# Causal masks applied by 256-column float32r matmuls, and value products contracted over all 128 partitions

A Trainium2 kernel in Tile, reviewed for correctness before it was run.

## The reference

~~~python
import math
import jax, jax.numpy as jnp
from jax import lax
import numpy as np
D_MODEL = 2048
BATCH = 1
SEQ = 512
DEPTH = 1
N_META = 16
BLOCK_Q = 128
SB_HEADS = 8
SB_HEAD_DIM = 128
SB_WIDTH = SB_HEADS * SB_HEAD_DIM
DIFF_HEADS = 8
DIFF_QK_DIM = 64
DIFF_V_DIM = 2 * DIFF_QK_DIM
DIFF_QK_WIDTH = DIFF_HEADS * 2 * DIFF_QK_DIM
DIFF_WIDTH = DIFF_HEADS * DIFF_V_DIM
MIX_WIDTH = SB_WIDTH + DIFF_WIDTH
IN_SIZES = (SB_WIDTH, SB_WIDTH, SB_WIDTH, SB_WIDTH,
            DIFF_QK_WIDTH, DIFF_QK_WIDTH, DIFF_WIDTH, DIFF_WIDTH)
IN_WIDTH = 4 * SB_WIDTH + 2 * DIFF_QK_WIDTH + 2 * DIFF_WIDTH
ROPE_THETA = 500000.0
ROT_DIM = DIFF_QK_DIM // 4
RMS_EPS = 1e-6
SUBLN_EPS = 1e-5
kernel_name = "hybrid_stickbreak_diffattn_layer"
def rms_norm(x, w, eps=RMS_EPS):
    xf = x.astype(jnp.float32)
    y = xf * lax.rsqrt(jnp.mean(xf * xf, axis=-1, keepdims=True) + eps)
    return (y * w.astype(jnp.float32)).astype(x.dtype)
def lambda_init_for(layer):
    return 0.8 - 0.6 * math.exp(-0.3 * layer)
def partial_rope(x, cos, sin):
    half = ROT_DIM // 2
    c = cos[None, :, None, None, :]
    s = sin[None, :, None, None, :]
    x1 = x[..., :half]
    x2 = x[..., half:ROT_DIM]
    return jnp.concatenate([x1 * c - x2 * s, x2 * c + x1 * s, x[..., ROT_DIM:]], axis=-1)
def stick_breaking_block(q, k, v, q_pos, k_pos):
    z = jnp.einsum('bhqd,bhkd->bhqk', q, k) / math.sqrt(q.shape[-1])
    mask = k_pos[None, :] < q_pos[:, None]
    log_beta = jax.nn.log_sigmoid(z)
    log_keep = jnp.where(mask, jax.nn.log_sigmoid(-z), 0.0)
    tail = lax.cumsum(log_keep, axis=3, reverse=True) - log_keep
    a = jnp.where(mask, jnp.exp(log_beta + tail), 0.0)
    return jnp.einsum('bhqk,bhkd->bhqd', a, v)
def diff_attention_block(q, k, v, lam, q_pos, k_pos):
    s = jnp.einsum('bhcqd,bhckd->bhcqk', q, k) / math.sqrt(q.shape[-1])
    mask = k_pos[None, :] <= q_pos[:, None]
    p = jax.nn.softmax(jnp.where(mask, s, -jnp.inf), axis=-1)
    w = p[:, :, 0] - lam * p[:, :, 1]
    return jnp.einsum('bhqk,bhkd->bhqd', w, v)
def setup_inputs(seed: int = 0) -> dict:
    key = jax.random.key(seed)
    ks = jax.random.split(key, 13)
    f32 = jnp.float32
    x = jax.random.normal(ks[0], (BATCH, SEQ, D_MODEL), f32)
    meta = jax.random.normal(ks[1], (N_META, D_MODEL), f32)
    norm_w = 1.0 + 0.02 * jax.random.normal(ks[2], (DEPTH, D_MODEL), f32)
    w_in = jax.random.normal(ks[3], (DEPTH, D_MODEL, IN_WIDTH), f32) * D_MODEL ** -0.5
    q_norm_w = 1.0 + 0.02 * jax.random.normal(ks[4], (DEPTH, DIFF_QK_DIM), f32)
    k_norm_w = 1.0 + 0.02 * jax.random.normal(ks[5], (DEPTH, DIFF_QK_DIM), f32)
    lambda_q1 = 0.1 * jax.random.normal(ks[6], (DEPTH, DIFF_QK_DIM), f32)
    lambda_k1 = 0.1 * jax.random.normal(ks[7], (DEPTH, DIFF_QK_DIM), f32)
    lambda_q2 = 0.1 * jax.random.normal(ks[8], (DEPTH, DIFF_QK_DIM), f32)
    lambda_k2 = 0.1 * jax.random.normal(ks[9], (DEPTH, DIFF_QK_DIM), f32)
    subln_w = 1.0 + 0.02 * jax.random.normal(ks[10], (DEPTH, DIFF_V_DIM), f32)
    w_out = jax.random.normal(ks[11], (DEPTH, MIX_WIDTH, D_MODEL), f32) * MIX_WIDTH ** -0.5
    return {"x": x, "meta": meta, "norm_w": norm_w, "w_in": w_in,
            "q_norm_w": q_norm_w, "k_norm_w": k_norm_w,
            "lambda_q1": lambda_q1, "lambda_k1": lambda_k1,
            "lambda_q2": lambda_q2, "lambda_k2": lambda_k2,
            "subln_w": subln_w, "w_out": w_out}
def reference(x, meta, norm_w, w_in, q_norm_w, k_norm_w, lambda_q1, lambda_k1,
              lambda_q2, lambda_k2, subln_w, w_out):
    f32 = jnp.float32
    b, seq = x.shape[0], x.shape[1]
    h = jnp.concatenate(
        [jnp.broadcast_to(meta[None].astype(x.dtype), (b, N_META, D_MODEL)), x], axis=1)
    t_all = h.shape[1]
    pos = jnp.arange(t_all, dtype=f32)
    inv_freq = ROPE_THETA ** (-jnp.arange(0, ROT_DIM, 2, dtype=f32) / ROT_DIM)
    ang = pos[:, None] * inv_freq[None, :]
    cos, sin = jnp.cos(ang), jnp.sin(ang)
    split_at = list(np.cumsum(IN_SIZES)[:-1])
    real_blocks = [(N_META + i * BLOCK_Q, N_META + (i + 1) * BLOCK_Q)
                   for i in range(seq // BLOCK_Q)]
    for l in range(DEPTH):
        last = l == DEPTH - 1
        q_start = N_META if last else 0
        blocks = ([] if last else [(0, N_META)]) + real_blocks
        lam_init = lambda_init_for(l)
        u = rms_norm(h, norm_w[l])
        proj = jnp.einsum('btd,de->bte', u, w_in[l])
        sb_q, sb_k, sb_v, sb_g, df_q, df_k, df_v, df_g = jnp.split(proj, split_at, axis=-1)
        def heads(t, n, d):
            return t.reshape(b, t.shape[1], n, d).transpose(0, 2, 1, 3).astype(f32)
        sbq = heads(sb_q[:, q_start:], SB_HEADS, SB_HEAD_DIM)
        sbk = heads(sb_k, SB_HEADS, SB_HEAD_DIM)
        sbv = heads(sb_v, SB_HEADS, SB_HEAD_DIM)
        dq = df_q.reshape(b, t_all, DIFF_HEADS, 2, DIFF_QK_DIM).astype(f32)
        dk = df_k.reshape(b, t_all, DIFF_HEADS, 2, DIFF_QK_DIM).astype(f32)
        dq = partial_rope(rms_norm(dq, q_norm_w[l]), cos, sin).transpose(0, 2, 3, 1, 4)
        dk = partial_rope(rms_norm(dk, k_norm_w[l]), cos, sin).transpose(0, 2, 3, 1, 4)
        dq = dq[:, :, :, q_start:]
        dv = heads(df_v, DIFF_HEADS, DIFF_V_DIM)
        lam = (jnp.exp(jnp.sum(lambda_q1[l].astype(f32) * lambda_k1[l].astype(f32)))
               - jnp.exp(jnp.sum(lambda_q2[l].astype(f32) * lambda_k2[l].astype(f32)))
               + lam_init)
        sb_outs, df_outs = [], []
        for (a, e) in blocks:
            q_pos = jnp.arange(a, e)
            k_pos = jnp.arange(e)
            qa, qe = a - q_start, e - q_start
            sb_outs.append(stick_breaking_block(
                sbq[:, :, qa:qe], sbk[:, :, :e], sbv[:, :, :e], q_pos, k_pos))
            df_outs.append(diff_attention_block(
                dq[:, :, :, qa:qe], dk[:, :, :, :e], dv[:, :, :e], lam, q_pos, k_pos))
        t_q = t_all - q_start
        sb_o = jnp.concatenate(sb_outs, axis=2).transpose(0, 2, 1, 3).reshape(b, t_q, SB_WIDTH)
        df_o = jnp.concatenate(df_outs, axis=2).transpose(0, 2, 1, 3)
        df_o = (rms_norm(df_o, subln_w[l], SUBLN_EPS) * (1.0 - lam_init)).reshape(b, t_q, DIFF_WIDTH)
        mixed = jnp.concatenate(
            [sb_o * jax.nn.silu(sb_g[:, q_start:].astype(f32)),
             df_o * jax.nn.silu(df_g[:, q_start:].astype(f32))], axis=-1).astype(h.dtype)
        y = jnp.einsum('bte,ed->btd', mixed, w_out[l])
        h = jnp.concatenate([h[:, :q_start], h[:, q_start:] + y], axis=1)
    return h[:, N_META:]
_drawn_inputs = setup_inputs
def setup_inputs(seed=0):
    import zlib
    import numpy as np
    out = dict(_drawn_inputs(seed))
    spreads = {}
    factors = {'norm_w': 3.761,
     'q_norm_w': 8.0,
     'k_norm_w': 8.0,
     'lambda_q1': 6.971,
     'lambda_k2': 8.0,
     'subln_w': 22.897}
    for name, (base, spread) in spreads.items():
        noise = np.random.default_rng([zlib.crc32(name.encode()), seed]).standard_normal(out[name].shape)
        drawn = base * np.exp(spread * noise) if base else spread * noise
        out[name] = __import__('jax').numpy.asarray(drawn.astype(out[name].dtype))
    for name, factor in factors.items():
        out[name] = (out[name] * factor).astype(out[name].dtype)
    return out
~~~

## The kernel before

This version passed the check below.

~~~python
import math
from contextlib import ExitStack
import numpy as np
import concourse.bacc as bacc
import concourse.bass as bass
import concourse.tile as tile
from concourse import mybir
from concourse.bass_utils import run_bass_kernel_spmd
F32 = mybir.dt.float32
F32R = mybir.dt.float32r
BF16 = mybir.dt.bfloat16
AF = mybir.ActivationFunctionType
ALU = mybir.AluOpType
AX = mybir.AxisListType
P = 128
META = 16
SEQ = 512
T = META + SEQ
QH = SEQ // 2
MH = META // 2
TH = QH + MH
KT = 16
NH = 8
NB = SEQ // P
NKB = 5
H = KT // 2
HO = H - 1
PACE = 0.218
NP = KT - 2 * HO
EPS = 1e-6
SUB_EPS = 1e-5
NEG = -1.0e30
SB_SCALE = 1.0 / math.sqrt(128.0)
DF_SCALE = 1.0 / 8.0
LAM_INIT = 0.8 - 0.6 * math.exp(-0.3 * 0)
C_ID, C_MSB, C_MDF, C_BLK, C_ONE = 0, 128, 256, 384, 512
C_COS = 640
C_SIN = C_COS + T
C_COL = C_SIN + T
C_N = C_COL + 8
M_NW, M_QW, M_KW, M_SW, M_LAM = 0, 16, 17, 18, 19
M_N = 19 + 256
SHUF = [(j + 8) if j < 8 else (j - 8) if j < 16 else j for j in range(32)]
B11, B21, B22, T1, T3, T4, T2 = range(7)
STEPS = (("a", "a11", B11), ("d", "s1", T1), ("b", "a12", B21), ("a", "s2", T2),
         ("c", "a22", T4), ("a", "s3", T3), ("e", "s4", B22))
def pairs():
    o = []
    for h in range(NH - 1):
        o += [("d_kv", h, 40 + h, 48 + h), ("d_qg", h, 32 + h, 56 + h)]
        o += [("s_kv", h, 8 + h, 16 + h), ("s_qg", h, h, 24 + h)]
    h = NH - 1
    o += [("d_kv", h, 40 + h, 48 + h), ("qq", h, 32 + h, h), ("s_kv", h, 8 + h, 16 + h), ("gg", h, 56 + h, 24 + h)]
    return o
def out_pairs():
    return [("o", 2 * i, 2 * i, 2 * i + 1) for i in range(8)]
def mix_order():
    return [e for h in range(NH) for e in (8 + h, h)]
def build(nc, tc, ctx, hT, win, wout, wpl, xT, prm, cst, out):
    V, S, G, PE = nc.vector, nc.scalar, nc.gpsimd, nc.tensor
    hp = tc.high_priority
    cp = ctx.enter_context(tc.tile_pool(name="cp", bufs=1))
    up = ctx.enter_context(tc.tile_pool(name="up", bufs=1))
    wp = ctx.enter_context(tc.tile_pool(name="wp", bufs=1))
    ap_ = ctx.enter_context(tc.tile_pool(name="ap", bufs=1))
    ww = ctx.enter_context(tc.tile_pool(name="ww", bufs=1))
    sp = ctx.enter_context(tc.tile_pool(name="sp", bufs=1))
    pp = ctx.enter_context(tc.tile_pool(name="pp", bufs=2, space=bass.MemoryType.PSUM))
    dp = ctx.enter_context(tc.tile_pool(name="dp", bufs=1, space=bass.MemoryType.DRAM))
    def ps_at(name):
        return pp.tile([P, 1024], F32, tag="at", name=name)
    def ps_pj(name):
        return pp.tile([P, 512], F32, tag="pj", name=name, bufs=4)
    def st_tile(name):
        return ww.tile([P, T], F32, tag="st", name=name, bufs=5)
    def w1_tile(name, dt=F32):
        return ww.tile([P, T], dt, tag="w1", name=name, bufs=2)
    def w3_tile(name, dt=F32):
        return ww.tile([P, T], dt, tag="w3", name=name, bufs=2)
    def sh_tile(name):
        return ww.tile([P, T], F32, tag="sh", name=name)
    half = lambda t: t.rearrange("p (c n) -> p c n", c=2)
    def place(t, c, q):
        return [(t[:, META + c * QH:META + (c + 1) * QH], slice(0, QH))] + (
            [] if q else [(t[:, c * MH:(c + 1) * MH], slice(QH, TH))])
    half_ps = lambda t: t.rearrange("p (c n) -> p c n", c=2)[:, :, :TH]
    def split(hi, lo, src, E=V):
        S.activation(hi, src, AF.Copy)
        E.tensor_tensor(lo, src, hi.bitcast(F32), op=ALU.subtract)
    nc.scalar.preload_act_table_set("natural_log_exp_and_others")
    pr = cp.tile([P, M_LAM], F32, name="pr")
    nc.scalar.dma_start(pr, prm[:, :M_LAM])
    plan = pairs() + out_pairs()
    last_in = len(pairs()) - 1
    raw = {}
    wops = {}
    QUADS = ("a11", "a21", "a22", "a12")
    LOADS = ("a21", "a11", "a12", "a22")
    LOADS_OUT = ("a11", "a22", "a21", "a12")
    def depth(s):
        return H if s <= last_in else HO
    def units(s):
        return slice(0, 4), slice(4, depth(s))
    def w_load(s, which):
        o = s - last_in - 1
        if which == "pl":
            t = (cos_t, sin_t)[s % 2][:, :2 * NP * P].rearrange("p (k n) -> p k n", n=P)
            nc.sync.dma_start(t, wpl[o])
        else:
            t = wp.tile([P, H, P], F32, tag="wr", name=f"wr{s}{which}", bufs=6)[:, :depth(s)]
            if s > 0:
                nc.sync.dma_start(t, w_dram(s, which))
        raw[s, which] = t
    def w_dram(s, which):
        o = s - last_in - 1
        return (win[s] if o < 0 else wout[o])[QUADS.index(which)]
    SUMS = {"s1": ("a21", "a22"), "s2": ("a21", "a11"), "s4": ("a21", "a12"), "s3": ("a11", "a21")}
    NEXT = {"s1": "s2", "s2": "s4", "a11": "s3"}
    OUT_SUMS = {"s1": ("a21", "a21", "a22", ALU.add), "s2": ("a11", "a21", "a11", ALU.add),
                "s3": ("a21", "a11", "a22", ALU.subtract), "s4": ("a12", "a12", "a11", ALU.add)}
    def w_add(s, which):
        place, more = SUMS[which]
        nc.gpsimd.dma_start(raw[s, place], w_dram(s, more), accum_op=ALU.add)
    def w_loads(s):
        order = QUADS if s == 1 else LOADS
        for which in () if s == len(plan) else order if s <= last_in else (*LOADS_OUT, "pl"):
            w_load(s, which)
            if which == "a21" and 1 < s <= last_in:
                w_add(s, "s1")
    def w_split(src, nm, spare=None):
        n = src.shape[1]
        if spare:
            hi, lo = (pool.tile([P, 4, P], F32R, tag=tag, name=nm + tag)[:, :n] for pool, tag in spare)
        else:
            hi = wp.tile([P, 4, P], F32R, tag="wh", name=nm + "_h", bufs=4)[:, :n]
            lo = wp.tile([P, 4, P], F32R, tag="wl", name=nm + "_l", bufs=4)[:, :n]
        split(hi, lo, src)
        return hi, lo
    def w_halves(s, u, *which):
        v = units(s)[u]
        if s == 0:
            ts = [raw[s, x][:, v] for x in which]
        else:
            t = wp.tile([P, 2, 4, P], F32, tag="wr", name=f"wr{s}{which[0]}{u}", bufs=6)
            ts = [t[:, j, :v.stop - v.start] for j in range(2)]
        for t, x in zip(ts, which):
            nc.sync.dma_start(t, (win[s] if s == 0 else wout[0])[QUADS.index(x)][:, v])
            raw[s, x, u] = t
    def w_half(s, which, u, spare=None):
        v = units(s)[u]
        src = raw[s, which][:, v] if s == 1 else raw[s, which, u]
        with hp(offset=600):
            wops.setdefault((s, which), []).append((v, *w_split(src, f"w{s}{which}{v.start}", spare)))
    def w_prep(s, which):
        sums = SUMS if s <= last_in else OUT_SUMS
        src = raw[s, sums[which][0] if which in sums else which]
        for v in (slice(0, 2 * NP),) if which == "pl" else units(s):
            if s > last_in and which in OUT_SUMS:
                o, x, y, op = OUT_SUMS[which]
                with hp(offset=600):
                    G.tensor_tensor(raw[s, o][:, v], raw[s, x][:, v], raw[s, y][:, v], op=op)
            with hp(offset=600):
                wops.setdefault((s, which), []).append((v, *w_split(src[:, v], f"w{s}{which}{v.start}")))
        if s <= last_in and which in NEXT:
            with hp(offset=600):
                w_add(s, NEXT[which])
    def preps():
        for s in range(1, len(plan)):
            if s == last_in + 1:
                continue
            while (s, "a22") not in raw or (s, "a12") not in raw:
                yield
            if s == 1:
                for quads, _ in ROWS:
                    for u in range(2):
                        for which in quads:
                            w_half(s, which, u)
                            yield
                continue
            for which in ("a11", "s1", "a12", "pl", "s2", "a22", "s3", "s4"):
                if which == "pl" and s <= last_in:
                    continue
                w_prep(s, which)
                yield
    ahead = preps()
    ut = [tuple(up.tile([P, 7, TH], F32R, name=f"ut{x}{k}") for x in "hl") for k in range(H)]
    us = [tuple(t.rearrange("p a n -> p (a n)")[:, k * T:(k + 1) * T] for t in ut[HO]) for k in range(NP)]
    def combine(k, x, y, n, E, L=V):
        hl = [t[:, :, :n] for t in ut[k]]
        xs, ys = half(x), half(y)
        E.tensor_tensor(xs[:, 0], xs[:, 0], xs[:, 1], op=ALU.add)
        E.tensor_tensor(xs[:, 1], xs[:, 1], ys[:, 1], op=ALU.subtract)
        split(*(t[:, T1:T3 + 1] for t in hl), xs)
        E.tensor_tensor(ys[:, 1], ys[:, 1], xs[:, 0], op=ALU.subtract)
        E.tensor_tensor(ys[:, 0], ys[:, 0], ys[:, 1], op=ALU.add)
        split(*(t[:, T4:T2 + 1] for t in hl), ys, L)
    def mm(o, w, u, start, stop, more=False):
        PE.matmul(o, w[0], u[0], start=start, stop=False, skip_group_check=more)
        PE.matmul(o, w[0], u[1], start=False, stop=False, skip_group_check=more)
        PE.matmul(o, w[1], u[0], start=False, stop=stop, skip_group_check=more)
    ROWS = ((("a11", "a21"), slice(B11, T2 + 1, T2)), (("a12", "a22"), slice(B21, B22 + 1)))
    def direct(s, k, row, banks, start, stop):
        quads, where = ROWS[row]
        for e, which in enumerate(quads):
            v, *w = wops[s, which][k // 4]
            for c in range(2):
                o = banks[e][c]
                mm(o, [x[:, k - v.start] for x in w], [x[:, where][:, c, :o.shape[1]] for x in ut[k]], start, stop)
    nw = lambda k: pr[:, M_NW + k:M_NW + k + 1]
    ones_in = cp.tile([P, P], F32, name="ident")
    V.memset(ones_in, 1.0 / 2048.0)
    cos_t = cp.tile([P, T], F32, name="cos_t")
    sin_t = cp.tile([P, T], F32, name="sin_t")
    rstd = cp.tile([P, T], F32, name="rstd")
    ps = ps_at("ps_ms")
    msv = half_ps(ps)
    hts = []
    for pool, tag, n in ((ww, "st", 5), (ww, "w1", 2), (ww, "w3", 2), (ww, "sh", 1), (sp, "vh", 1), (sp, "vl", 1)):
        hts += [pool.tile([P, T], F32, tag=tag, name=f"h_{tag}{j}", bufs=n) for j in range(n)]
    for pool, tag in ((sp, "sdk"), (ap_, "a")):
        t = pool.tile([P, 3, T], F32, tag=tag, name="h_" + tag)
        hts += [t[:, j] for j in range(3)]
    order_h = [k + j for k in range(H) for j in (0, H)]
    ht = dict(zip(order_h, hts))
    for which in QUADS:
        w_load(0, which)
    def h_loads(*ks):
        for k in ks:
            nc.sync.dma_start(ht[k], hT[k])
    h_loads(0)
    w_halves(0, 0, "a11", "a21")
    h_loads(H)
    w_halves(0, 0, "a12", "a22")
    h_loads(*order_h[2:6])
    w_halves(0, 1, "a11", "a21", "a12", "a22")
    h_loads(*order_h[6:])
    w_loads(1)
    pj0 = [[ps_pj(f"pj0{e}{c}")[:, :TH] for c in range(2)] for e in range(2)]
    spare = {"a11": ((sp, "dq0"), (sp, "dq1")), "a21": ((ap_, "ath0"), (ap_, "atl0"))}
    for j, k in enumerate(order_h):
        row, k_ = divmod(k, H)
        quads, where = ROWS[row]
        if k_ in (0, 4):
            for which in quads:
                w_half(0, which, k_ // 4, spare.get(which) if k_ else None)
        hi, lo = (t[:, where] for t in ut[k_])
        x = ht[k]
        t = (cos_t, sin_t, rstd, hts[KT])[j % 4]
        S.activation(t, x, AF.Square)
        S.activation(x, x, AF.Copy, scale=nw(k))
        S.activation(hi, half(x), AF.Copy)
        V.tensor_tensor(lo, half(x), hi.bitcast(F32), op=ALU.subtract)
        direct(0, k_, row, pj0, j == 0, j == KT - 1)
        for c in range(2):
            PE.matmul(msv[:, c], ones_in, t[:, c * TH:(c + 1) * TH], start=(j == 0), stop=(j == KT - 1))
        if row:
            combine(k_, ht[k_], x, TH, (G, G, V, G, V, V, G, G)[k_])
    for _ in range(4):
        next(ahead)
    ident = ones_in
    nc.sync.dma_start(ident, cst[:, C_ID:C_ID + P])
    cols = cp.tile([P, 8], F32, name="cols")
    nc.sync.dma_start(cols, cst[:, C_COL:C_COL + 8])
    nc.sync.dma_start(cos_t, cst[:, C_COS:C_COS + T])
    nc.sync.dma_start(sin_t, cst[:, C_SIN:C_SIN + T])
    blk64, e0, one128 = cols[:, 0:2], cols[:, 2:3], cols[:, 4:6]
    stage = st_tile("stage")[:, :512]
    nc.sync.dma_start(stage, cst[:, P:640])
    idb = cp.tile([P, P], BF16, name="idb")
    V.tensor_copy(idb, ident)
    msb = cp.tile([P, P], BF16, name="msb")
    V.tensor_copy(msb, stage[:, C_MSB - P:C_MSB])
    mdf = cp.tile([P, P], BF16, name="mdf")
    V.tensor_copy(mdf, stage[:, C_MDF - P:C_MDF])
    ones = cp.tile([P, 8], F32, name="ones")
    one = [ones[:, j:j + 1] for j in range(4)].pop
    ones_t = one()
    V.memset(ones_t, 1.0)
    mhalf = cp.tile([P, 2 * NKB], F32, name="mhalf")
    V.memset(mhalf, -0.5)
    t = w1_tile("rin_t")
    ms = w3_tile("rin_ms")
    for c in range(2):
        for dst, sl in place(ms, c, False):
            V.tensor_scalar(dst, msv[:, c, sl], EPS, None, op0=ALU.add)
    S.activation(t, ms, AF.Ln)
    S.activation(rstd, t, AF.Exp, scale=-0.5)
    G.tensor_tensor(t, rstd, rstd, op=ALU.mult)
    V.tensor_tensor(t, ms, t, op=ALU.mult)
    V.tensor_scalar(t, t, -0.5, 1.5, op0=ALU.mult, op1=ALU.add)
    V.tensor_tensor(rstd, rstd, t, op=ALU.mult)
    rq = cp.tile([P, 4], F32, name="rq")
    rqs = cp.tile([P, 4], F32, name="rqs")
    nrqs = cp.tile([P, 4], F32, name="nrqs")
    rq2 = cp.tile([P, 4], F32, name="rq2")
    rk = cp.tile([P, NKB], F32, name="rk")
    rk2 = cp.tile([P, NKB], F32, name="rk2")
    V.memset(rk, 1.0)
    ps = ps_at("ps_rq")
    for i in range(NB):
        PE.matmul(ps[:, i:i + 1], rstd[:, META + P * i:META + P * (i + 1)], e0, start=True, stop=True)
    for i in range(NKB):
        m = min(P, T - P * i)
        PE.matmul(ps[:m, 4 + i:5 + i], rstd[:, P * i:P * i + m], e0, start=True, stop=True)
    V.tensor_copy(rq, ps[:, 0:4])
    V.tensor_copy(rk[:, 0:4], ps[:, 4:8])
    V.tensor_copy(rk[:META, 4:5], ps[:META, 8:9])
    V.tensor_scalar(rqs, rq, SB_SCALE, None, op0=ALU.mult)
    V.tensor_scalar(nrqs, rq, -SB_SCALE, None, op0=ALU.mult)
    V.tensor_tensor(rq2, rq, rq, op=ALU.mult)
    V.tensor_tensor(rk2, rk, rk, op=ALU.mult)
    nlam = one()
    lt = st_tile("lt")
    nc.sync.dma_start(lt[:, 128:384], prm[:, M_LAM:])
    lv = lt[:, 128:384].rearrange("p (a b d) -> p a b d", a=2, b=2)
    lt = lt[:, :128].rearrange("p (a d) -> p a d", a=2)
    ld = ones[:, 4:6]
    le = ones[:, 6:8]
    V.tensor_tensor(lt, lv[:, :, 0, :], lv[:, :, 1, :], op=ALU.mult)
    V.tensor_reduce(ld, lt, axis=AX.X, op=ALU.add)
    S.activation(le, ld, AF.Exp)
    V.tensor_tensor(nlam, le[:, 1:2], le[:, 0:1], op=ALU.subtract)
    V.tensor_scalar(nlam, nlam, -LAM_INIT, None, op0=ALU.add)
    qw8 = one()
    V.tensor_scalar(qw8, pr[:, M_QW:M_QW + 1], DF_SCALE, None, op0=ALU.mult)
    kw = pr[:, M_KW:M_KW + 1]
    sw8 = one()
    V.tensor_scalar(sw8, pr[:, M_SW:M_SW + 1], 1.0 - LAM_INIT, None, op0=ALU.mult)
    def product(o, ws, b, start=True, stop=True, more=False):
        depth = ws[-1][0].stop
        m = o.shape[1]
        for v, *w in ws:
            for k in range(v.start, v.stop):
                mm(o, [x[:, k - v.start] for x in w], [x[:, b, :m] for x in ut[k]],
                   start and k == 0, stop and k == depth - 1, more)
                yield
    def plain(o, e, c, ws, more):
        m = o.shape[1]
        for k in range(NP):
            mm(o, [x[:, e * NP + k] for x in ws[0][1:]], [x[:, c * TH:c * TH + m] for x in us[k]],
               False, more or k == NP - 1, more)
            yield
    late = []
    def proj_pair(s, dst, base=None):
        n = TH if plan[s][0].endswith("kv") else QH
        banks = {}
        def bank(x):
            if x not in banks:
                banks[x] = ps_pj(f"pj{s}{x}")[:, :n]
            return banks[x]
        def ev(x):
            return wp.tile([P, TH], F32, tag="ev", name=f"ev{s}_{x}", bufs=4)[:, :n]
        def copied(x, name):
            t = ev(name)
            with hp(offset=600):
                S.activation(t, bank(x), AF.Copy)
            return t
        def onto_base(e, c, x, op=ALU.add):
            if base:
                with hp(offset=600):
                    G.tensor_tensor(base(e, c), base(e, c), x, op=op)
        def final(x, e, c, y, op=ALU.add):
            if (s, "pl") in wops:
                while late:
                    late.pop()()
                yield from plain(bank(x), e, c, wops[s, "pl"], x == "a")
            if base:
                y, op = base(e, c), ALU.add
            with hp(offset=600):
                for d, sl in dst(e, c):
                    V.tensor_tensor(d, bank(x)[:, sl], y[:, sl], op=op)
        if s != last_in:
            w_loads(s + 1)
        for x, which, b in STEPS:
            more = which in ("s2", "s3")
            yield from product(bank(x), wops[s, which], b, not more, x in "ad" or s <= last_in, more)
            next(ahead, None)
            if which == "a11":
                m1 = copied(x, "a")
                onto_base(0, 0, m1)
            elif which == "s1":
                m5 = copied(x, "d")
                onto_base(1, 1, m5)
            elif which == "a12":
                yield from final(x, 0, 0, m1)
            elif which == "s2":
                u4 = ev("u")
                with hp(offset=600):
                    V.tensor_tensor(u4, bank(x), m5, op=ALU.add)
                onto_base(0, 1, u4, ALU.subtract)
            elif which == "s3":
                u3 = copied(x, "g")
                onto_base(1, 0, u3, ALU.subtract)
                yield from final("c", 1, 0, u3, ALU.subtract)
                yield from final(x, 1, 1, m5)
            elif which == "s4":
                yield from final(x, 0, 1, u4, ALU.subtract)
        next(ahead, None)
    def copy(ds, bank):
        for d, sl in ds:
            with hp(offset=600):
                S.activation(d, bank[:, sl], AF.Copy)
    def second_pair(dst):
        s, n = 1, QH
        banks = [[ps_pj(f"pj{s}{'ad'[c]}{e}")[:, :n] for c in range(2)] for e in range(2)]
        w_loads(s + 1)
        def part(row, to, stop, more=False):
            for u, v in enumerate(units(s)):
                for e in range(2):
                    _, *w = wops[s, ROWS[row][0][e]][u]
                    for k in range(v.start, v.stop):
                        for b, c in to:
                            mm(banks[e][c], [x[:, k - v.start] for x in w], [x[:, b, :n] for x in ut[k]],
                               row + k == 0, stop and k == H - 1, more and c == 0)
                            yield
                    if to[0][0] != B11:
                        next(ahead, None)
        yield from part(0, [(B11, 0)], True)
        m = [wp.tile([P, TH], F32, tag="ev", name=f"ev{s}_{e}", bufs=4)[:, :n] for e in range(2)]
        for e in range(2):
            copy([(m[e], slice(0, n))], banks[e][0])
        yield from part(0, [(T1, 1)], False)
        yield from part(1, [(B21, 0), (B22, 1)], True, True)
        for e in range(2):
            copy(dst(e, 0), banks[e][0])
            with hp(offset=600):
                for d, sl in dst(e, 1):
                    V.tensor_tensor(d, banks[e][1][:, sl], m[e], op=ALU.subtract)
    at_off = [0, 256, 640, 1152]
    a_all = ap_.tile([P, 1152 + T], F32, tag="a", name="a_all")
    G.memset(a_all, 0.0)
    a_t = [a_all[:, at_off[i]:at_off[i] + min(P * (i + 2), T)] for i in range(NB)]
    def v_tiles(raw_v, nm):
        G.tensor_tensor(raw_v, raw_v, rstd, op=ALU.mult)
        pt = ps_at(nm + "_pt")
        for b in range(NKB):
            m = min(P, T - b * P)
            PE.transpose(pt[:m, b * P:(b + 1) * P], raw_v[:, b * P:b * P + m], ident)
        vh = sp.tile([P, NKB, P], F32R, tag="vh", name=nm + "_vh")
        vl = sp.tile([P, NKB, P], F32R, tag="vl", name=nm + "_vl")
        pv = pt[:, :NKB * P].rearrange("p (b n) -> p b n", b=NKB)
        split(vh[:, :4], vl[:, :4], pv[:, :4])
        split(vh[:META, 4], vl[:META, 4], pv[:META, 4])
        return vh, vl
    def gate(g, nm, w_tile):
        gf = g[:, META:]
        G.tensor_tensor(gf, gf, rstd[:, META:], op=ALU.mult)
        sg = w_tile(nm + "_sg")[:, :SEQ]
        S.activation(sg, gf, AF.Sigmoid)
        G.tensor_tensor(gf, gf, sg, op=ALU.mult)
        return gf
    def s_views(ps, i):
        n = META + P * (i + 1)
        if n <= 512:
            return n, ps[:, :n], [(ps[:, :max(n, 256)], slice(0, max(n, 256)))], ps[:, n - P:n]
        v = half_ps(ps)
        return n, v, [(v[:, c], slice(c * TH, (c + 1) * TH)) for c in range(2)], v[:, 1, TH - P:]
    def sview(t, i):
        return t if i < 3 else half(t)
    def pv_product(vh, vl, nm, res, gate, tail, last=False):
        starts = [0, 112, 240, 256, 256]
        ops = []
        if last:
            at = [ps_at(f"{nm}_at{j}") for j in range(2)]
        def turned(b):
            i0 = max(b - 1, 0)
            if last:
                pt = (at[0][:, :SEQ], at[1][:, :SEQ], at[1][:, SEQ:])[b % 3]
            else:
                pt = ps_at(f"{nm}_at{b}")[:, :SEQ]
            kk = P if b < 4 else META
            for i in range(i0, NB):
                PE.transpose(pt[:kk, i * P:(i + 1) * P], a_t[i][:, b * P:b * P + kk], ident)
            q0 = starts[b]
            h, l = (ap_.tile([P, SEQ - starts[b % 2]], F32R, tag=f"at{x}{b % 2}",
                             name=f"{nm}_a{x}{b}")[:kk, :SEQ - q0] for x in "hl")
            d = max(i0 * P, q0)
            split(h[:, d - q0:], l[:, d - q0:], pt[:kk, d:])
            if d > q0:
                for t in (h, l):
                    G.memset(t[:, :d - q0].bitcast(F32), 0.0)
            ops.append((b, kk, h, l))
        turned(0)
        yield 1.3
        turned(1)
        yield 2
        po = at[0][:, SEQ:] if last else ps_pj(nm + "_o")
        for n in range(NKB):
            b, kk, h, l = ops[n]
            qs = slice(starts[b], SEQ)
            for n_, (x, y) in enumerate(((vh, h), (vh, l), (vl, h))):
                PE.matmul(po[:, qs], x[:kk, b], y[:kk], start=(b == 0 and n_ == 0),
                          stop=(b == NKB - 1 and n_ == 2))
            if n + 2 < NKB:
                turned(n + 2)
            if n + 2 == NKB - 1 and tail:
                projected.append("a")
            if n == 1 and not tail:
                gs = gate()
            yield 1.1
        while tail and "u" not in projected:
            yield 0.3
        res += [po, gate() if tail else gs]
    mixed_d = [dp.tile([P, SEQ], F32, tag=f"mix{e}", name=f"mixd{e}") for e in range(16)]
    order = mix_order()
    projected = []
    def mixed(e, gs):
        if e in order[-2:]:
            hi, lo = us[order.index(e) - 2 * HO]
            split(half(hi)[:, :, :QH], half(lo)[:, :, :QH], half(gs))
        else:
            nc.sync.dma_start(mixed_d[e], gs)
    def sb_keys(hd, rk_, kst):
        nm = f"sb{hd}"
        yield 0.5
        G.tensor_tensor(rk_, rk_, rstd, op=ALU.mult)
        sk = sp.tile([P, 2, T], F32R, tag="sdk", name=nm + "_sk")
        split(sk[:, 0], sk[:, 1], rk_)
        kst.append(sk)
    def sb_head(hd, kst, rv, rq_, rg):
        nm = f"sb{hd}"
        sk = kst[0]
        kh, kl = sk[:, 0], sk[:, 1]
        qh, ql = (sp.tile([P, SEQ], F32R, tag=f"dq{j}", name=f"{nm}_q{j}") for j in range(2))
        split(qh, ql, rq_[:, META:])
        yield 2
        for i in range(NB):
            n, view, spans, diag = s_views(ps_at(f"{nm}_s{i}"), i)
            qs = slice(i * P, (i + 1) * P)
            for j, (o, cs) in enumerate(spans):
                PE.matmul(o, qh[:, qs], kh[:, cs], start=True, stop=False)
                if j == len(spans) - 1:
                    PE.matmul(diag, idb, msb, start=False, stop=False)
                PE.matmul(o, qh[:, qs], kl[:, cs], start=False, stop=False)
                PE.matmul(o, ql[:, qs], kh[:, cs], start=False, stop=True)
            keep = w1_tile(f"{nm}_k{i}")[:, :n]
            beta = w3_tile(f"{nm}_b{i}")[:, :n]
            S.activation(sview(keep, i), view, AF.Sigmoid, scale=nrqs[:, i:i + 1])
            S.activation(sview(beta, i), view, AF.Sigmoid, scale=rqs[:, i:i + 1])
            run = sh_tile(f"{nm}_r{i}")[:, :n]
            V.tensor_tensor_scan(run[:, ::-1], keep[:, ::-1], ones_t.to_broadcast([P, n]), 1.0,
                                 op0=ALU.mult, op1=ALU.mult)
            V.tensor_tensor(a_t[i][:, :n - 1], beta[:, :n - 1], run[:, 1:], op=ALU.mult)
            V.memset(a_t[i][:, n - 1:n], 0.0)
            yield 1.5 if i < 3 else 2.5
        vh, vl = v_tiles(rv, nm)
        yield 1
        res = []
        last = hd == NH - 1
        yield from pv_product(vh, vl, nm, res, lambda: gate(rg[0], nm, w1_tile), hd == NH - 1, last)
        po, gs = res
        V.tensor_tensor(gs, po, gs, op=ALU.mult)
        mixed(hd, gs)
        yield 1
    lo_half, hi_half = slice(0, 64), slice(64, 128)
    halves = (lo_half, hi_half)
    def rope(x, ts, nm, A=G, B=G):
        n = ts.stop - ts.start
        sh = sh_tile(nm + "_sh")[:, :n]
        V.stream_shuffle(sh, x, SHUF)
        A.tensor_tensor(sh, sh, sin_t[:, ts], op=ALU.mult)
        B.tensor_tensor(x, x, cos_t[:, ts], op=ALU.mult)
        V.tensor_tensor(x, x, sh, op=ALU.add)
    def small(nb, nm):
        return sp.tile([P, nb, 2], F32, tag="sm", name=nm, bufs=4)
    def rows_rsqrt(ms, nb, scale, scale2, eps, nm):
        bc = [P, nb, 2]
        m, r = small(nb, nm + "_m"), small(nb, nm + "_r")
        if scale2 is None:
            V.tensor_scalar(m, ms, eps, None, op0=ALU.add)
        else:
            V.tensor_tensor(m, ms, scale2.unsqueeze(2).to_broadcast(bc), op=ALU.mult)
            V.tensor_scalar(m, m, eps, None, op0=ALU.add)
        G.tensor_tensor(r, m, mhalf[:, :2 * nb].rearrange("p (a c) -> p a c", c=2), op=ALU.pow)
        if scale is not None:
            V.tensor_tensor(r, r, scale.unsqueeze(2).to_broadcast(bc), op=ALU.mult)
        return r
    def along(r, nb, nc_, nm):
        ps = ps_at(nm)
        for b in range(nb):
            m = min(P, T - b * P)
            for c in range(nc_):
                w = P // nc_
                PE.matmul(ps[c * w:(c + 1) * w, b * P:b * P + m], r[:, b, c:c + 1].to_broadcast([P, w]),
                          ident[:, :m], start=True, stop=True)
        return ps
    def diff_q(hd, q, qst):
        nm = f"df{hd}"
        qf = q[:, META:]
        qsq = w1_tile(nm + "_qsq")[:, :SEQ]
        S.activation(qsq, qf, AF.Square)
        S.activation(qf, qf, AF.Copy, scale=qw8)
        yield 1.5
        pm = ps_at(nm + "_qm")
        for i in range(NB):
            PE.matmul(pm[:, 2 * i:2 * i + 2], qsq[:, i * P:(i + 1) * P], blk64, start=True, stop=True)
        r = rows_rsqrt(pm[:, 0:8].rearrange("p (a c) -> p a c", c=2), NB, rq, rq2, EPS, nm + "_q")
        rope(qf, slice(META, T), nm + "_q", *((G, G) if hd == 0 else (G, G)))
        for c in range(2):
            t = sp.tile([P, SEQ], F32R, tag=f"dq{c}", name=f"{nm}_qs{c}")
            h = halves[c]
            S.activation(t[h], qf[h], AF.Copy)
            V.tensor_tensor(t[halves[1 - c]], qf[h], t[h].bitcast(F32), op=ALU.subtract)
            qst.append(t)
        qst.append(r)
        yield 4
    def diff_k(hd, k, kst):
        nm = f"df{hd}"
        ksq = w1_tile(nm + "_ksq")
        S.activation(ksq, k, AF.Square)
        S.activation(k, k, AF.Copy, scale=kw)
        yield 1.5
        pm = ps_at(nm + "_km")
        for b in range(NKB):
            m = min(P, T - b * P)
            PE.matmul(pm[:m, 2 * b:2 * b + 2], ksq[:, b * P:b * P + m], blk64, start=True, stop=True)
        mk = small(NKB, nm + "_mk")
        G.memset(mk, 1.0)
        V.tensor_copy(mk[:, :4], pm[:, 0:8].rearrange("p (a c) -> p a c", c=2))
        V.tensor_copy(mk[:META, 4], pm[:META, 8:10])
        r = rows_rsqrt(mk, NKB, rk, rk2, EPS, nm + "_k")
        bc = along(r, NKB, 2, nm + "_bc")[:, :T]
        rope(k, slice(0, T), nm + "_k", *((G, G) if hd == 0 else (G, G)))
        V.tensor_tensor(k, k, bc, op=ALU.mult)
        dk = sp.tile([P, 4, T], F32R, tag="sdk", name=nm + "_dk")
        for c in range(2):
            th, tl, h, o = dk[:, c], dk[:, 2 + c], halves[c], halves[1 - c]
            S.activation(th[h], k[h], AF.Copy)
            V.tensor_tensor(tl[h], k[h], th[h].bitcast(F32), op=ALU.subtract)
            S.activation(th[o], k[h], AF.Copy)
            S.activation(tl[o], tl[h].bitcast(F32), AF.Copy)
        kst.append(dk)
        yield 1
    def diff_head(hd, kst, rv, rq_, rg):
        nm = f"df{hd}"
        qst = []
        yield from diff_q(hd, rq_, qst)
        rqn = qst.pop()
        dk = kst[0]
        for i in range(NB):
            qs = slice(i * P, (i + 1) * P)
            pts = []
            sums = sp.tile([P, 2], F32, tag="sums", name=f"{nm}_sum{i}", bufs=2)
            for c in range(2):
                n, view, spans, diag = s_views(ps_at(f"{nm}_s{i}{c}"), i)
                for j, (o, cs) in enumerate(spans):
                    PE.matmul(o, qst[c][:, qs], dk[:, c, cs], start=True, stop=False)
                    if j == len(spans) - 1:
                        PE.matmul(diag, idb, mdf, start=False, stop=False)
                    PE.matmul(o, qst[c][:, qs], dk[:, 2 + c, cs], start=False, stop=True)
                mxn = sp.tile([P, 1], F32, tag="mxn", name=f"{nm}_mx{i}{c}", bufs=4)
                V.tensor_reduce(mxn, view, axis=AX.XY if i == 3 else AX.X, op=ALU.max, negate=True)
                V.tensor_tensor(mxn, mxn, rqn[:, i, c:c + 1], op=ALU.mult)
                pt = (w1_tile, w3_tile)[c](f"{nm}_p{i}{c}")[:, :n]
                S.activation(sview(pt, i), view, AF.Exp, bias=mxn, scale=rqn[:, i, c:c + 1],
                             accum_out=sums[:, c:c + 1])
                pts.append(pt)
            rec = sp.tile([P, 2], F32, tag="rec", name=f"{nm}_rec{i}", bufs=2)
            V.reciprocal(rec, sums)
            cf = sp.tile([P, 1], F32, tag="cf", name=f"{nm}_cf{i}", bufs=2)
            V.tensor_tensor(cf, rec[:, 1:2], nlam, op=ALU.mult)
            V.tensor_scalar(pts[0], pts[0], rec[:, 0:1], None, op0=ALU.mult)
            V.scalar_tensor_tensor(a_t[i][:, :n], pts[1], cf, pts[0], op0=ALU.mult, op1=ALU.add)
            yield (2.2, 3.3, 2.5, 4.5)[i]
        vh, vl = v_tiles(rv, nm)
        yield 1
        res = []
        tail = hd == NH - 1
        def free(name):
            return sp.tile([P, T], F32, tag="vl", name=name) if tail else w3_tile(name)
        yield from pv_product(vh, vl, nm, res, lambda: gate(rg[0], nm, free), tail)
        po, gs = res
        osq = w1_tile(nm + "_osq")[:, :SEQ]
        S.activation(osq, po, AF.Square)
        V.tensor_tensor(gs, po, gs, op=ALU.mult)
        yield 2
        pm = ps_at(nm + "_om")
        for i in range(NB):
            PE.matmul(pm[:, 2 * i:2 * i + 2], osq[:, i * P:(i + 1) * P], one128, start=True, stop=True)
        r = rows_rsqrt(pm[:, 0:8].rearrange("p (a c) -> p a c", c=2), NB, None, None, SUB_EPS, nm + "_o")
        bc = along(r, NB, 1, nm + "_bo")[:, :SEQ]
        V.scalar_tensor_tensor(gs, gs, sw8, bc, op0=ALU.mult, op1=ALU.mult)
        mixed(8 + hd, gs)
        yield 1
    class Pace:
        def __init__(self):
            self.gen, self.left = None, 0.0
        def start(self, gen):
            self.drain()
            self.gen, self.left = gen, 0.0
        def tick(self, n=1.0):
            self.left -= n
            while self.gen is not None and self.left <= 0:
                x = next(self.gen, None)
                if x is None:
                    self.gen = None
                else:
                    self.left += x
        def drain(self):
            while self.gen is not None:
                self.left = 0
                self.tick(0)
    pace, early = Pace(), Pace()
    def step(*paces):
        for p in paces:
            p.tick(PACE)
    def kv_pair(s, kst):
        res = [st_tile(f"o{s}{x}") for x in "ab"]
        if s == 0:
            for e in range(2):
                for c in range(2):
                    copy(place(res[e], c, False), pj0[e][c])
        else:
            for _ in proj_pair(s, lambda e, c: place(res[e], c, False)):
                step(pace)
        early.start((diff_k if plan[s][0] == "d_kv" else sb_keys)(plan[s][1], res[0], kst))
        return res[1]
    def q_pair(s, *paces):
        res = [st_tile(f"o{s}{x}") for x in "ab"]
        dst = lambda e, c: place(res[e], c, True)
        for _ in second_pair(dst) if s == 1 else proj_pair(s, dst):
            step(early, *paces)
        early.drain()
        return res
    for s in range(0, last_in + 1, 4):
        hd = plan[s][1]
        kst = []
        v = kv_pair(s, kst)
        q, g = q_pair(s + 1, pace)
        if hd < NH - 1:
            pace.start(diff_head(hd, kst, v, q, [g]))
            kst = []
            v = kv_pair(s + 2, kst)
            q, g = q_pair(s + 3, pace)
            pace.start(sb_head(hd, kst, v, q, [g]))
        else:
            gates = [], []
            pace.start(diff_head(hd, kst, v, q, gates[0]))
            q, kst = g, []
            v = kv_pair(s + 2, kst)
            class Tail(Pace):
                def tick(self, n):
                    if "a" in projected:
                        Pace.tick(self, n)
            tail = Tail()
            tail.start(sb_head(hd, kst, v, q, gates[1]))
            for x, t in zip(gates, q_pair(s + 3, pace, tail)):
                x.append(t)
            projected.append("u")
            pace.drain()
            pace = tail
    def spread(k, row, x):
        where = ROWS[row][1]
        split(*(t[:, where, :QH] for t in ut[k]), half(x))
    def staging(k):
        kind = "cwswcws"[k]
        if kind == "c":
            return cos_t[:, :SEQ], sin_t[:, :SEQ]
        if kind == "s":
            return [st_tile(f"mr{k}{x}")[:, :SEQ] for x in "ab"]
        t = wp.tile([P, 2, SEQ], F32, tag="wr", name=f"mr{k}", bufs=6)
        return t[:, 0], t[:, 1]
    s = last_in + 1
    banks = [[ps_pj(f"pj{s}{e}{c}")[:, :QH] for c in range(2)] for e in range(2)]
    pace.tick(0)
    held = {}
    def stage(k):
        held[k] = staging(k)
        for j in range(2):
            nc.sync.dma_start(held[k][j], mixed_d[order[k + j * HO]])
    w_halves(s, 0, "a11", "a21")
    stage(0)
    w_halves(s, 0, "a12", "a22")
    for k in range(1, 4):
        stage(k)
    w_halves(s, 1, "a11", "a21")
    w_halves(s, 1, "a12", "a22")
    for k in range(HO):
        for row in range(2):
            pace.tick(0)
            if k in (0, 4):
                for which in ROWS[row][0]:
                    w_half(s, which, k // 4)
            spread(k, row, held[k][row])
            direct(s, k, row, banks, k + row == 0, k + row == HO)
            pace.tick(2)
        combine(k, *held[k], QH, (V, G, V, G, G, G, G)[k], (V, V, V, V, V, G, V)[k])
        if k + 4 < HO:
            stage(k + 4)
    w_load(s, "pl")
    w_prep(s, "pl")
    w_loads(s + 1)
    for _ in range(3):
        next(ahead)
    rows0 = plan[s][2:]
    xr0 = [st_tile(f"xr{s}_{e}")[:, :SEQ] for e in range(2)]
    for t, r in zip(xr0, rows0):
        nc.sync.dma_start(t, xT[r])
    def onto(x, bank):
        with hp(offset=600):
            V.tensor_tensor(x, bank, x, op=ALU.add)
    for e in range(2):
        for c in range(2):
            onto(half(xr0[e])[:, c], banks[e][c])
    def rest():
        pace.drain()
        for e in range(2):
            for c in range(2):
                o = ps_pj(f"pl{e}{c}")[:, :QH]
                for k in range(NP):
                    mm(o, [x[:, e * NP + k] for x in wops[last_in + 1, "pl"][0][1:]],
                       [x[:, c * TH:c * TH + QH] for x in us[k]], k == 0, k == NP - 1)
                onto(half(xr0[e])[:, c], o)
            nc.sync.dma_start(out[rows0[e] * P:(rows0[e] + 1) * P], xr0[e])
    late.append(rest)
    for s in range(last_in + 2, len(plan)):
        last = s == len(plan) - 1
        rows = plan[s][2:]
        xr = [st_tile(f"xr{s}_{e}")[:, :SEQ] for e in range(2)]
        for t, r in zip(xr, rows):
            nc.sync.dma_start(t, xT[r])
        part = lambda e, c: half(xr[e])[:, c]
        for _ in proj_pair(s, lambda e, c: [(part(e, c), slice(0, QH))], part):
            pace.tick(0.5)
        for t, r in zip(xr, rows):
            for c in range(2) if last else (slice(0, 2),):
                nc.sync.dma_start(half(out[r * P:(r + 1) * P])[:, c], half(t)[:, c])
def constants():
    c = np.zeros((P, C_N), np.float32)
    r = np.arange(P)
    c[:, C_ID:C_ID + P] = np.eye(P)
    c[:, C_MSB:C_MSB + P] = np.where(r[None, :] >= r[:, None], NEG, 0.0)
    c[:, C_MDF:C_MDF + P] = np.where(r[None, :] > r[:, None], NEG, 0.0)
    c[:, C_BLK:C_BLK + P] = np.where(r[None, :] // 64 == r[:, None] // 64, 1.0 / 64.0, 0.0)
    c[:, C_ONE:C_ONE + P] = 1.0 / 128.0
    inv = (np.float32(500000.0) ** (-np.arange(0, 16, 2, dtype=np.float32) / np.float32(16))).astype(np.float32)
    ang = np.arange(T, dtype=np.float32)[None, :] * inv[:, None]
    cos, sin = np.cos(ang).astype(np.float32), np.sin(ang).astype(np.float32)
    c[:, C_COS:C_COS + T] = 1.0
    for b in (0, 64):
        c[b:b + 8, C_COS:C_COS + T] = cos
        c[b + 8:b + 16, C_COS:C_COS + T] = cos
        c[b:b + 8, C_SIN:C_SIN + T] = -sin
        c[b + 8:b + 16, C_SIN:C_SIN + T] = sin
    c[:64, C_COL] = 1.0 / 64.0
    c[64:, C_COL + 1] = 1.0 / 64.0
    c[0, C_COL + 2] = 1.0
    c[:, C_COL + 4:C_COL + 6] = 1.0 / 128.0
    return c
def quadrants(w, es, n):
    o = np.empty((len(es), 4, P, n, P), np.float32)
    for s, e in enumerate(es):
        for q, (j, c) in enumerate(((0, 0), (1, 0), (1, 1), (0, 1))):
            o[s, q] = w[c * n:(c + 1) * n, :, e[j], :].transpose(1, 0, 2)
    return o
def kernel(x, meta, norm_w, w_in, q_norm_w, k_norm_w, lambda_q1, lambda_k1,
           lambda_q2, lambda_k2, subln_w, w_out):
    f = lambda a: np.asarray(a)
    x, meta, w_in, w_out = f(x), f(meta), f(w_in), f(w_out)
    rows = [x[0, :QH], meta[:MH], x[0, QH:], meta[MH:]]
    hT = np.ascontiguousarray(np.concatenate(rows, 0).T.reshape(KT, P, T))
    w4 = w_in[0].reshape(KT, P, 64, P)
    o4 = w_out[0].reshape(KT, P, 16, P)[mix_order()]
    wi = quadrants(w4, [es for _, _, *es in pairs()], H)
    oes = [es for _, _, *es in out_pairs()]
    wo = quadrants(o4, oes, HO)
    wp = np.stack([o4[2 * HO:, :, es, :].transpose(1, 2, 0, 3).reshape(P, 2 * NP, P) for es in oes])
    xT = np.ascontiguousarray(x[0].T.reshape(16, P, SEQ))
    lam = np.concatenate([f(a).reshape(64) for a in (lambda_q1, lambda_k1, lambda_q2, lambda_k2)])
    prm = np.concatenate([
        f(norm_w)[0].reshape(KT, P).T,
        np.tile(f(q_norm_w)[0], 2)[:, None],
        np.tile(f(k_norm_w)[0], 2)[:, None],
        f(subln_w)[0][:, None],
        np.broadcast_to(lam[None, :], (P, 256))], axis=1)
    prm = np.ascontiguousarray(prm)
    arrays = {"in_hT": hT, "in_win": wi, "in_wout": wo, "in_wpl": wp, "in_xT": xT,
              "in_prm": prm, "in_cst": constants()}
    nc = bacc.Bacc("TRN2", target_bir_lowering=False, num_devices=1,
                   dynamic_dma_scratch_size=2048)
    args = [nc.dram_tensor(n, a.shape, mybir.dt.from_np(a.dtype), kind="ExternalInput").ap()
            for n, a in arrays.items()]
    out = nc.dram_tensor("out_0_dram", (2048, SEQ), F32, kind="ExternalOutput").ap()
    with tile.TileContext(nc, schedule_with_timeline_sim=True) as tc, ExitStack() as ctx:
        build(nc, tc, ctx, *args, out)
    r = run_bass_kernel_spmd(nc, [arrays], core_ids=[0])
    return np.ascontiguousarray(r.results[0]["out_0_dram"].T).reshape(1, SEQ, 2048)
~~~

## The change

The causal masks of both attention kinds move from a 128-column bf16 matmul to a float32r matmul with 256 moving columns. The mask becomes the stationary operand, stored key by query, and the moving operand is a window of `zid`, a zero strip holding an identity, which puts the mask at the right key columns. The value products now always contract over 128 partitions: the 16-row last key block gets zeroed value rows and reuses the weight tiles of block 2, so every matmul of these groups has one dtype and one array shape.

~~~diff
--- before.py
+++ after.py
@@ -265,13 +265,14 @@
     nc.sync.dma_start(sin_t, cst[:, C_SIN:C_SIN + T])
     blk64, e0, one128 = cols[:, 0:2], cols[:, 2:3], cols[:, 4:6]
     stage = st_tile("stage")[:, :512]
     nc.sync.dma_start(stage, cst[:, P:640])
-    idb = cp.tile([P, P], BF16, name="idb")
-    V.tensor_copy(idb, ident)
-    msb = cp.tile([P, P], BF16, name="msb")
+    zid = cp.tile([P, 3 * P - META], F32R, name="zid")
+    G.memset(zid.bitcast(F32), 0.0)
+    V.tensor_copy(zid[:, P:2 * P], ident)
+    msb = cp.tile([P, P], F32R, name="msb")
     V.tensor_copy(msb, stage[:, C_MSB - P:C_MSB])
-    mdf = cp.tile([P, P], BF16, name="mdf")
+    mdf = cp.tile([P, P], F32R, name="mdf")
     V.tensor_copy(mdf, stage[:, C_MDF - P:C_MDF])
     ones = cp.tile([P, 8], F32, name="ones")
     one = [ones[:, j:j + 1] for j in range(4)].pop
     ones_t = one()
@@ -437,8 +438,10 @@
             m = min(P, T - b * P)
             PE.transpose(pt[:m, b * P:(b + 1) * P], raw_v[:, b * P:b * P + m], ident)
         vh = sp.tile([P, NKB, P], F32R, tag="vh", name=nm + "_vh")
         vl = sp.tile([P, NKB, P], F32R, tag="vl", name=nm + "_vl")
+        for t in (vh, vl):
+            G.memset(t[:, 4].bitcast(F32), 0.0)
         pv = pt[:, :NKB * P].rearrange("p (b n) -> p b n", b=NKB)
         split(vh[:, :4], vl[:, :4], pv[:, :4])
         split(vh[:META, 4], vl[:META, 4], pv[:META, 4])
         return vh, vl
@@ -451,16 +454,17 @@
         return gf
     def s_views(ps, i):
         n = META + P * (i + 1)
         if n <= 512:
-            return n, ps[:, :n], [(ps[:, :max(n, 256)], slice(0, max(n, 256)))], ps[:, n - P:n]
+            e = max(n, 256)
+            return n, ps[:, :n], [(ps[:, :e], slice(0, e))], (ps[:, e - 256:e], zid[:, e - n:e - n + 256])
         v = half_ps(ps)
-        return n, v, [(v[:, c], slice(c * TH, (c + 1) * TH)) for c in range(2)], v[:, 1, TH - P:]
+        return n, v, [(v[:, c], slice(c * TH, (c + 1) * TH)) for c in range(2)], (v[:, 1, TH - 256:], zid[:, :256])
     def sview(t, i):
         return t if i < 3 else half(t)
     def pv_product(vh, vl, nm, res, gate, tail, last=False):
         starts = [0, 112, 240, 256, 256]
-        ops = []
+        ops, full = [], []
         if last:
             at = [ps_at(f"{nm}_at{j}") for j in range(2)]
         def turned(b):
             i0 = max(b - 1, 0)
@@ -471,26 +475,28 @@
             kk = P if b < 4 else META
             for i in range(i0, NB):
                 PE.transpose(pt[:kk, i * P:(i + 1) * P], a_t[i][:, b * P:b * P + kk], ident)
             q0 = starts[b]
-            h, l = (ap_.tile([P, SEQ - starts[b % 2]], F32R, tag=f"at{x}{b % 2}",
-                             name=f"{nm}_a{x}{b}")[:kk, :SEQ - q0] for x in "hl")
+            if b < 4:
+                full.append([ap_.tile([P, SEQ - starts[b % 2]], F32R, tag=f"at{x}{b % 2}", name=f"{nm}_a{x}{b}")
+                             for x in "hl"])
+            h, l = (t[:kk, :SEQ - q0] for t in full[min(b, 2 + b % 2)])
             d = max(i0 * P, q0)
             split(h[:, d - q0:], l[:, d - q0:], pt[:kk, d:])
             if d > q0:
                 for t in (h, l):
                     G.memset(t[:, :d - q0].bitcast(F32), 0.0)
-            ops.append((b, kk, h, l))
+            ops.append((b, *(t[:, :SEQ - q0] for t in full[min(b, 2 + b % 2)])))
         turned(0)
         yield 1.3
         turned(1)
         yield 2
         po = at[0][:, SEQ:] if last else ps_pj(nm + "_o")
         for n in range(NKB):
-            b, kk, h, l = ops[n]
+            b, h, l = ops[n]
             qs = slice(starts[b], SEQ)
             for n_, (x, y) in enumerate(((vh, h), (vh, l), (vl, h))):
-                PE.matmul(po[:, qs], x[:kk, b], y[:kk], start=(b == 0 and n_ == 0),
+                PE.matmul(po[:, qs], x[:, b], y, start=(b == 0 and n_ == 0),
                           stop=(b == NKB - 1 and n_ == 2))
             if n + 2 < NKB:
                 turned(n + 2)
             if n + 2 == NKB - 1 and tail:
@@ -529,9 +535,9 @@
             qs = slice(i * P, (i + 1) * P)
             for j, (o, cs) in enumerate(spans):
                 PE.matmul(o, qh[:, qs], kh[:, cs], start=True, stop=False)
                 if j == len(spans) - 1:
-                    PE.matmul(diag, idb, msb, start=False, stop=False)
+                    PE.matmul(diag[0], msb, diag[1], start=False, stop=False)
                 PE.matmul(o, qh[:, qs], kl[:, cs], start=False, stop=False)
                 PE.matmul(o, ql[:, qs], kh[:, cs], start=False, stop=True)
             keep = w1_tile(f"{nm}_k{i}")[:, :n]
             beta = w3_tile(f"{nm}_b{i}")[:, :n]
@@ -645,9 +651,9 @@
                 n, view, spans, diag = s_views(ps_at(f"{nm}_s{i}{c}"), i)
                 for j, (o, cs) in enumerate(spans):
                     PE.matmul(o, qst[c][:, qs], dk[:, c, cs], start=True, stop=False)
                     if j == len(spans) - 1:
-                        PE.matmul(diag, idb, mdf, start=False, stop=False)
+                        PE.matmul(diag[0], mdf, diag[1], start=False, stop=False)
                     PE.matmul(o, qst[c][:, qs], dk[:, 2 + c, cs], start=False, stop=True)
                 mxn = sp.tile([P, 1], F32, tag="mxn", name=f"{nm}_mx{i}{c}", bufs=4)
                 V.tensor_reduce(mxn, view, axis=AX.XY if i == 3 else AX.X, op=ALU.max, negate=True)
                 V.tensor_tensor(mxn, mxn, rqn[:, i, c:c + 1], op=ALU.mult)
@@ -828,10 +834,10 @@
 def constants():
     c = np.zeros((P, C_N), np.float32)
     r = np.arange(P)
     c[:, C_ID:C_ID + P] = np.eye(P)
-    c[:, C_MSB:C_MSB + P] = np.where(r[None, :] >= r[:, None], NEG, 0.0)
-    c[:, C_MDF:C_MDF + P] = np.where(r[None, :] > r[:, None], NEG, 0.0)
+    c[:, C_MSB:C_MSB + P] = np.where(r[:, None] >= r[None, :], NEG, 0.0)
+    c[:, C_MDF:C_MDF + P] = np.where(r[:, None] > r[None, :], NEG, 0.0)
     c[:, C_BLK:C_BLK + P] = np.where(r[None, :] // 64 == r[:, None] // 64, 1.0 / 64.0, 0.0)
     c[:, C_ONE:C_ONE + P] = 1.0 / 128.0
     inv = (np.float32(500000.0) ** (-np.arange(0, 16, 2, dtype=np.float32) / np.float32(16))).astype(np.float32)
     ang = np.arange(T, dtype=np.float32)[None, :] * inv[:, None]
~~~

## The check

The check is the build for the chip, then a run in the instruction-level simulator with its race detector on. The run must end, and the outputs must be finite and agree with the reference within bounds. The ways it can end:

A. it passes
B. a data race: two accesses to the same memory (SBUF, PSUM or DRAM) that nothing orders, a PSUM bank conflict among them
C. a semaphore race: a wait that different increments can meet, or an increment or clear that is not ordered with a wait and can change what the wait sees
D. deadlock or hang: instructions wait on each other for ever, whether the build finds the cycle, the simulator stops, or the run times out
E. NaN or inf turns up in an output or on the way
F. wrong values: finite, but they differ from the reference by more than the check allows
G. a read of memory that was never written or still holds another tile's data, or an access out of bounds
H. the build refuses the kernel: no space, an operand or instruction that the hardware rules do not allow, or a check of the builder such as low-precision accumulation
I. the chip stops the program with an error

## The review, before the run

**Mask orientation.** The old product `idb.T @ msb` gave the mask itself, indexed query by key. The new one, `PE.matmul(diag[0], msb, diag[1], ...)`, gives `out[q, j] = msb[j - off, q]`. `constants()` now sets NEG where row >= column (row > column for `mdf`), so rows are keys and columns are queries. Keys k >= q are masked for stick-breaking and k > q for the differential heads, as in the reference.

**Mask windows.** The identity sits at columns 128..255 of `zid`, which is 368 wide.
- i=0: n=144, e=256. The window is `zid[:, 112:368]`, ending exactly at the tile's edge, and the identity lands at PSUM columns 16..143, which is n-128..n-1.
- i=1: PSUM 16:272 with `zid[:, 0:256]`, identity at 144..271.
- i=2: PSUM 144:400, identity at 272..399.
- i=3: `v[:, 1, 8:264]`, identity at 136..263, equal to the old `TH - P:`.

Each window lies in one 2 KiB bank and inside the columns that the preceding `start=True` matmul wrote, so it accumulates on set bits. The extra columns add zero. Both callers use `diag[0]` and `diag[1]`, and `idb` has no user left.

**Initialisation of `zid`.** `G.memset(zid.bitcast(F32), 0.0)` covers the whole tile before `V.tensor_copy(zid[:, P:2 * P], ident)`. Tile orders that overlap and the DMA that refills `ident`. Zeroing a float32r tile through an F32 view already occurs in `turned`.

**Numerics.** NEG is -1e30 and finite, so 0 * NEG is zero and 1 * NEG stays finite. Sigmoid and Exp saturate as before.

**Value products, the riskiest data path.** For b=4 only 16 rows are valid, yet `PE.matmul(po[:, qs], x[:, b], y, ...)` reads 128.
- Stationary: `G.memset(t[:, 4].bitcast(F32), 0.0)` zeroes block 4 of both `vh` and `vl`. The later `split(vh[:META, 4], ...)` refills 16 rows, and Tile orders the overlapping writes.
- Moving: `full[min(b, 2 + b % 2)]` gives indices 0, 1, 2, 3, 2, so block 4 uses block 2's tile.
- Block 2 has q0=240 and d=240, so it writes all 128 partitions of columns 0..271. Block 4 reads columns 0..255.
- Rows 16..127 therefore hold finite older weights multiplied by exact zeros. This is the same tile object, so there is no read of a released slot and no NaN fill.
- Rows 0..15 are complete: columns 128..255 come from `split`, and 0..127 from the existing memset.

**Reuse order.** `turned(4)` is emitted at n=2, after block 2's three matmuls, so Tile sees a write after reads within one tile. Blocks 0 to 3 have the same shapes as before.

**Slots.** The first writer of `vh` and `vl` is now Pool. They still wait for the previous head's PV readers, and the yields and emission order are unchanged. In the tail, the `vl` tile used for `_sg` keeps its place in the tag order. No new slot cycle appears.

**PSUM.** Two 2-bank `at` slots plus four `pj` banks still make eight.

**SBUF space, the place deserving least trust.** Bytes per partition before the change, with small tiles rounded up to 32:
- `cp` 8,032; `up` 16 × 7,392 = 118,272; `wp` 45,184.
- `ap` 14,016; `ww` 21,120; `sp` 18,240.

The total is 224,864. The change replaces 768 bytes by 1,472 + 512 + 512 = 2,496, giving 226,592. The Trainium skill's SBUF page gives 224 KiB active per partition less the DMA scratch. If `dynamic_dma_scratch_size=2048` means 2,048 bytes per partition, about 227,200 remain, leaving about 600 bytes. It fits, with room for a few small constants.

**Hardware rules.** Stationary operands are 128×128, moving operands at most 512 columns, and both operands of each changed matmul are float32r. Pool touches only SBUF.

Chances: A 0.86, B 0.01, C 0.01, D 0.02, E 0.01, F 0.02, G 0.02, H 0.05, I 0.00.

Forecast: A

## The result

The version passed the check. It also gave the right result on a Trainium2 chip.

## Why

The version passed, and the code shows what holds at each risky place. No run with a part left out is shown, so every slip below is not run.

**Mask orientation.** A matmul gives `lhsT.T @ rhs`. The mask became the stationary operand in `PE.matmul(diag[0], msb, diag[1], ...)`, so it enters transposed. `constants()` was changed in the same step to `np.where(r[:, None] >= r[None, :], NEG, 0.0)`, with rows as keys and columns as queries. Had only one of the two been changed, each diagonal block would have hidden the past and shown the future.

**Mask position.** The identity fills columns 128 to 255 of `zid`. For n=144 the output is PSUM 0:256 and the window is `zid[:, 112:368]`, so the identity falls on columns 16 to 143. For n=272 and n=400 the window is `zid[:, 0:256]`, and the identity falls on 144 to 271 and on 272 to 399. For the last query block, `v[:, 1, TH - 256:]` is columns 8 to 263 of the second half and the identity falls on 136 to 263. These are the last 128 keys each time. The first window ends at the tile's last column, so a strip one column narrower would have run off it.

**Accumulation.** Each window lies inside the span that the `start=True` matmul just before it wrote, in the same bank. The Trainium skill's PSUM page says that a matmul without the first flag adds where the written-bit is set. The bits were set, so the extra columns only add zero. A window reaching past its span would have overwritten instead of added there.

**The padded last key block.** The contraction is now 128 rows, but block 4 has 16 valid ones. `G.memset(t[:, 4].bitcast(F32), 0.0)` zeroes the value rows before `split(vh[:META, 4], ...)` fills the first 16. Without that memset, rows 16 to 127 would be unwritten or another tile's bytes.

The weight side must be finite, because zero times NaN is NaN. `full[min(b, 2 + b % 2)]` gives block 4 the tile object of block 2. Block 2 has q0 = d = 240 and `kk = P`, so it writes columns 0 to 271 of all 128 partitions, and block 4 reads columns 0 to 255. A fresh tile for block 4, as the old code allocated, would have left rows 16 to 127 without a write of their own.

**Order on the shared tile.** Within the trip for block n the three matmuls come before `turned(n + 2)`. Block 2's matmuls therefore precede `turned(4)` in the code, and Tile makes its writes wait for those reads. Sharing block 3's tile would have failed: `turned(4)` stands before block 3's matmuls, and would have replaced 16 of its rows first.

**Space.** The new constants and the wider masks add 1,728 bytes per partition by the review's count. The build accepted the kernel, so it fits.

**Not settled.** The run does not confirm the margin of about 600 bytes. It does not show how float32r rounds -1e30; the code needs only a large finite negative number. No timing is shown, so whether the change is faster is unknown.

## On a chip

A simulator pass leaves open whether the chip's own accumulation bits and float32r matmuls behave as simulated; the Trainium skill's PSUM page says that a mistake with those bits gives wrong numbers and no error. Here the run on a Trainium2 chip gave the right result, which closes this for the inputs used there.

## The review in hindsight

The forecast was right. The deciding step was the tile index: "`full[min(b, 2 + b % 2)]` gives indices 0, 1, 2, 3, 2, so block 4 uses block 2's tile", followed by the check that block 2 writes all 128 partitions of the columns that block 4 reads. That closed the NaN and stale-read suspicions for the weights; the memset of block 4 of `vh` and `vl` closed them for the values. The reuse order was closed by noting that `turned(4)` comes after block 2's matmuls.

The window arithmetic covered all four query blocks, including the one that ends at the edge of `zid`.

One step was thinner than the rest. "No new slot cycle appears" was stated from the first writer of `vh` and `vl`, the readers it waits for and an unchanged emission order. The interleaving of the last two heads, where `_sg` shares the `vl` tag, was not walked through. The build's success answers it. The space count rested on reading `dynamic_dma_scratch_size=2048` as bytes per partition, which the review marked as an assumption.

## What to carry to other kernels

When a contraction is padded to more rows, check both operands in the padding: one must be exactly zero, and the other must have been written with finite values in the same tile. When a tile is shared to supply those rows, confirm that the last read of its old contents stands before the new write in the code. When a mask moves from the moving to the stationary operand, its stored layout must be transposed with it. Check that a widened accumulating matmul stays inside the columns that the group's first matmul wrote, wherever it has to add to what is there.
